# A change to a kernel

A Trainium2 kernel in raw Bass. Each change is traced through the code before it is run; then its result is given, and at the end why.

## The inputs

From the reference program:

~~~python
D_MODEL = 1024
BATCH = 1
SEQ = 256
DEPTH = 1
DEC_BATCH = 1
DEC_SEQ = 64
PAST_LEN = 256
CHUNK = 64
EPS = 1e-6
GDN_HEADS = 4
GDN_DK = 128
GDN_DV = 128
CONV_W = 4
GDN_QK = GDN_HEADS * GDN_DK
GDN_VW = GDN_HEADS * GDN_DV
CONV_DIM = 2 * GDN_QK + GDN_VW
MLA_HEADS = 4
Q_RANK = 384
KV_RANK = 256
NOPE_DIM = 128
ROPE_DIM = 64
V_DIM = 128
QK_DIM = NOPE_DIM + ROPE_DIM
ROPE_THETA = 10000.0
Q_BLOCK = 128
MIX_WIDTH = GDN_VW + MLA_HEADS * V_DIM
IN_WIDTH = CONV_DIM + GDN_VW + 2 * GDN_HEADS + Q_RANK + KV_RANK + ROPE_DIM
N_MEM = 256
MEM_HEADS = 4
MEM_HEAD_DIM = 128
N_EXPERTS = 32
TOP_K = 4
D_FF = D_MODEL
SWIGLU_ALPHA = 1.702
SWIGLU_LIMIT = 7.0
MOE_BLOCK = 128
kernel_name = 'hybrid_gdn_mla_memxattn_moe_stream_step'
F32 = jnp.float32
~~~

The reference program's inputs, by name, type and shape:

~~~text
x_prompt: float32 [1, 256, 1024]
x_sample: float32 [1, 64, 1024]
cache_kv_latent: float32 [1, 1, 256, 256]
cache_k_rope: float32 [1, 1, 256, 64]
state_gdn: float32 [1, 1, 4, 128, 128]
state_conv: float32 [1, 1, 3, 1536]
cache_mem_k: float32 [1, 1, 256, 4, 128]
cache_mem_v: float32 [1, 1, 256, 4, 128]
mem_prompt: float32 [1, 256, 1024]
norm_mix: float32 [1, 1024]
w_in: float32 [1, 1024, 2760]
conv_w: float32 [1, 4, 1536]
a_log: float32 [1, 4]
dt_bias: float32 [1, 4]
gdn_norm: float32 [1, 128]
q_a_norm: float32 [1, 384]
w_qb: float32 [1, 384, 768]
kv_a_norm: float32 [1, 256]
w_kvb: float32 [1, 256, 1024]
q_norm: float32 [1, 192]
k_nope_norm: float32 [1, 128]
k_rope_norm: float32 [1, 64]
w_out: float32 [1, 1024, 1024]
norm_mem: float32 [1, 1024]
mem_norm: float32 [1, 1024]
w_mq: float32 [1, 1024, 512]
w_mk: float32 [1, 1024, 512]
w_mv: float32 [1, 1024, 512]
mq_norm: float32 [1, 128]
mk_norm: float32 [1, 128]
w_mo: float32 [1, 512, 1024]
norm_ffn: float32 [1, 1024]
w_router: float32 [1, 1024, 32]
b_router: float32 [1, 32]
w_gu: float32 [1, 32, 1024, 2048]
b_gu: float32 [1, 32, 2048]
w_down: float32 [1, 32, 1024, 1024]
b_down: float32 [1, 32, 1024]
~~~

## The kernel

This version passes the check below. Parts that the changes do not touch are left out, as marked.

~~~python
from contextlib import ExitStack
import numpy as np
import concourse.bass as bass
from concourse import mybir
F32 = mybir.dt.float32
BF16 = mybir.dt.bfloat16
I32 = mybir.dt.int32
ALU = mybir.AluOpType
ACT = mybir.ActivationFunctionType
AX = mybir.AxisListType.X
P = 128
D = 1024
KD = D // P
SEQ, DEC, PAST = 256, 64, 256
T = SEQ + DEC
TB = (T + P - 1) // P
# ... lines 17 to 29 left out
E, TOPK, FF = 32, 4, 1024
# ... lines 31 to 56 left out
    half = ROPE // 2
# ... lines 58 to 70 left out
def trunk_kernel(nc, x_prompt, x_sample, cache_kv_latent, cache_k_rope, state_gdn, state_conv, cache_mem_k,
# ... lines 72 to 76 left out
    with ctx:
# ... lines 78 to 80 left out
        def sem(name):
            if name not in sems:
                sems[name] = ctx.enter_context(nc.semaphore(name))
            return sems[name]
        ONCE = {
            "tensor": ["ab_tr", "gcum_mm", "gbc_mm", "qm_mm", "rank_mm", "cnt_mm", "gt_tr", "start_mm",
                       "list_mm"],
            "scalar": ["bexp_ready", "egc_ready", "kpe_ev", "gt_ev"],
# ... lines 89 to 94 left out
        def at(name):
            engine = next(engine for engine in ONCE if name in ONCE[engine])
            return sem(engine + "_events"), ONCE[engine].index(name) + 1
# ... lines 98 to 101 left out
        V, KV = VK[:, 0:8192], VK[:, 8192:12288]
        KT = KV[:, 2816:4096]
        RH = sb("small_weights", 6912)
        R, HM = RH[:, 0:4352], RH[:, 4352:6912]
        X = sb("x", TB * D)
# ... lines 107 to 111 left out
        PS = [ctx.enter_context(nc.psum_tensor(f"bank{i}", [P, 512], F32)) for i in range(8)]
# ... lines 113 to 152 left out
        x3 = X[:, :].rearrange("p (b d) -> p b d", b=TB)
# ... lines 154 to 167 left out
        GROUPS = [(0, 4), (4, 8), (8, 10)]
# ... lines 169 to 173 left out
        MT, KQ = units(3840, W), units(4480, W)
        TT2 = W[:, 5120:6400].rearrange("p (n a i) -> p n a i", n=NU2, a=2)
        pinv = units(6400, W)
        wT = W[:, 7040:8320].rearrange("p (s n i) -> p s n i", s=2, n=NU2)
        squares_junk = XS[:, 1536:2304]
        rope_tmp = XS[:, 2304:2816]
        vtok = XS[:, 0:1280].rearrange("p (n d) -> p n d", n=NU2)
        vnew = XS[:, 1280:1536].rearrange("p (u d) -> p u d", u=2)
        ebc = XS[:, 1536:2816].rearrange("p (s n i) -> p s n i", s=2, n=NU2)
        g2, decT, decB = units(3912, V), units(5192, V), units(5832, V)
        cqT = V[:, 2608:3568].rearrange("p (k t) -> p k t", k=3)
        latT = HM[:, 1280:2432].rearrange("p (k t) -> p k t", k=2)
        kT = W[:, 16512:18816].rearrange("p (h t) -> p h t", h=H)
        vk = W[:, 18816:21376].rearrange("p (b n) -> p b n", b=5)
        qTn = W[:, 21376:22656].rearrange("p (h t) -> p h t", h=H)
        qTr = W[0:ROPE, 22656:23936].rearrange("p (h t) -> p h t", h=H)
        kpeT = W[0:ROPE, 23936:24512]
        gstate = X[:, 0:1024].rearrange("p (s n) -> p s n", s=2)
        qraw = X[:, 1024:1792]
        lat_past = X[:, 1792:2304].rearrange("p (b n) -> p b n", b=2)
        kpe_past = X[:, 2304:2432].rearrange("p (b n) -> p b n", b=2)
        otok = X[:, 2432:2688].rearrange("p (u d) -> p u d", u=2)
        gts, beta, gcum, egc, kds = (SM[:, 200 + NU2 * i:200 + NU2 * (i + 1)] for i in range(5))
        t10a, t10b = SM[:, 250:260], SM[:, 260:270]
        eal = SM[:, 270:274]
        st = SM[:, 344:364]
        ssq = SM[:, 364:376]
        eglast = SM[:, 380:400].rearrange("p (s n) -> p s n", s=2)
        amx = SM[:, 400:402]
        asum = SM[:, 402:404]
        arec = SM[:, 404:406]
        lat_ss = SM[:, 408:417].rearrange("p (n b) -> p n b", n=3)
        lat_junk = [W[:, 22208:22592], W[:, 24320:24576], W[:, 22144:22208]]
        head_ss = SM[:, 432:480].rearrange("p (n h) -> p n h", h=H)
        prob = R[:, 1024:1664].rearrange("p (u n) -> p u n", u=2)
        probT = R[:, 1664:2432].rearrange("p (u n) -> p u n", u=2)
        om = V[:, 6272:7552].rearrange("p (h t) -> p h t", h=H)
        qmT = R[:, 2432:3712].rearrange("p (h t) -> p h t", h=H)
        cs_out = W[0:3, 13312:16384].rearrange("p (s n) -> p s n", s=2)
        wmq_sb = W[:, 0:4096].rearrange("p (k n) -> p k n", k=KD)
        wmo_sb = W[:, 4096:8192].rearrange("p (k n) -> p k n", k=4)
        xT = XS[:, 0:KD * T].rearrange("p (k t) -> p k t", k=KD)
        xsq = R[:, 3712:4352].rearrange("p (u t) -> p u t", u=2)
        qsq = V[:, 0:1280].rearrange("p (h t) -> p h t", h=H)
        qvar = V[:, 1280:2560].rearrange("p (h t) -> p h t", h=H)
        eps2 = R[:, 3712:4032]
# ... lines 220 to 225 stand in the diff
        def fixed(e):
            return [tile_at(TILES * e + t) for t in range(TILES)]
        def turned(i, c):
            return [(ap, name, i * (16 * TURN * TILES // SLOTN) + count)
                    for ap, name, count in (tile_at(TILES * (1 + c) + t) for t in range(TILES))]
        def extra(j):
            return [(slot_sb[t], f"ld_slot{t}", j * 16 + 16 * (TILES * E // SLOTN + 1)) for t in range(TILES)]
        xparts = V[:, 0:4608].bitcast(BF16).rearrange("p (b s d) -> p b s d", b=TB, s=3)
        bdn = V[0:E, 4608:5632]
        wr_sb = V[:, 5632:5888].rearrange("p (k n) -> p k n", k=KD)
        gateT = R[0:E, 1960:2344]
        slotT = R[:, 1024:1024 + TB * P]
        xgT = R[:, 1408:1920].rearrange("p (k t) -> p k t", k=KD)
        gt_sb, sig_sb, up_sb = XS[:, 0:512], XS[:, 512:1024], XS[:, 1024:1536]
        act_sb = XS[:, 1536:2048]
        actT = XS[:, 2048:2560].rearrange("p (k t) -> p k t", k=4)
        y_sb = XS[:, 2560:3072]
        sel = R[0:96, 1920:1952].bitcast(BF16)
        gcur = R[:, 1952:1955]
        gate = KT[:, 0:96].rearrange("p (b e) -> p b e", b=TB)
        rpos = KT[:, 256:355].rearrange("p (b e) -> p b e", b=TB)
        mask = KT[:, 356:452].rearrange("p (b e) -> p b e", b=TB)
        lg = KT[:, 452:560].rearrange("p (b e) -> p b e", b=TB)
        mrep = KT[:, 560:668].rearrange("p (b e) -> p b e", b=TB)
        top8 = KT[:, 668:692].rearrange("p (b e) -> p b e", b=TB)
        rep8 = KT[:, 692:716].rearrange("p (b e) -> p b e", b=TB)
        S = KT[:, 716:908].bitcast(BF16).rearrange("p (b a s) -> p b a s", b=TB, a=2)
        id3 = KT[0:96, 908:925].bitcast(BF16)
        identb = KT[:, 1212:1276].bitcast(BF16)
        cnt, tot, start = KT[0:E, 988:989], KT[0:E, 989:990], KT[0:E, 990:991]
        flags, pos4 = KT[0:E, 992:996], KT[0:E, 996:1000]
        hot = KT[0:E, 1000:1128].rearrange("p (b s) -> p b s", b=XTRA)
        xlist = KT[:, 1128:1200].bitcast(I32)
        ntop = KT[:, 1200:1203]
        gsum = KT[:, 1203:1206]
        def bcast(ap, shape, *axes):
            for a in axes:
                ap = ap.unsqueeze(a)
            return ap.broadcast_to(shape)
        def pieces(f):
            return [(upad[:, f, 0:SEQ], 0, SEQ), (upad[:, f, SEQ + 3:SEQ + 3 + DEC], SEQ, DEC)]
        kraws = [X[:, 1024:1536], W[:, 6400:6912]]
        def half(s):
            return slice(CH * s, CH * s + CH)
        def chunk(c):
            return slice(c * CH, (c + 1) * CH) if c < 4 else slice(SEQ + 3, SEQ + 3 + CH)
# ... lines 272 to 337 left out
        def _(sp):
# ... lines 339 to 344 left out
            load(x3[:, 0:2, :], b_major(x_prompt[0]), "ld_x")
            load(x3[0:DEC, 2, :], x_sample[0], "ld_x")
# ... lines 347 to 397 left out
            load(x3[:, 0:2, :], b_major(x_prompt[0]), "ld_x")
            load(x3[0:DEC, 2, :], x_sample[0], "ld_x")
# ... lines 400 to 423 left out
            load(bdn, b_down[0], "ld_wr")
# ... lines 425 to 431 left out
            def refill(n, i):
                sp.wait_ge(sem("tile_used"), i * (TURN * TILES) + (n - SLOTN + 1))
                dst, name, _ = tile_at(n)
                sp.dma_start(dst, tile_rows(bass.ds(i * TURN + n // TILES, 1), n % TILES, False)).then_inc(sem(name), 16)
            with sp.Fori(0, (E - 2) // TURN) as i:
                for n in range(SLOTN, SLOTN + TURN * TILES):
                    refill(n, i)
            for n in range(SLOTN + (E - 2) // TURN * TURN * TILES, E * TILES):
# ... lines 440 to 444 left out
            def store_rows(b):
                rows = P if b < 2 else DEC
                dst = yp[0][b * P:b * P + rows, :] if b < 2 else ys[0]
                sp.dma_start(dst, x3[0:rows, b, :]).then_inc(sem("st_out"), 16)
            for n in range(2 * TB):
# ... lines 450 to 453 left out
                sp.dma_start(dst[:, c:c + 512], x3[0:rows, b, c:c + 512]).then_inc(sem("st_out"), 16)
            with sp.If(n_extra > 0):
                with sp.Fori(0, n_extra) as j:
# ... lines 457 to 467 left out
        def _(pool):
# ... lines 469 to 489 left out
            for b in range(TB):
                pool.wait_ge(sem("x3_sq"), b + 1)
                v = ssq[:, 8 + b:9 + b]
                pool.tensor_scalar(v, v, 1.0 / D, EPS, ALU.mult, ALU.add).then_inc(sem("x3_rstd"), 1)
# ... lines 494 to 496 left out
        def _(act):
# ... lines 498 to 512 left out
            for b in range(TB):
                if b:
                    act.wait_ge(sem("row_sq"), b)
                squares(x3, b, b, x_junk, "row_sq")
# ... lines 517 to 562 left out
            def evacuate(pos):
# ... lines 564 to 575 left out
                elif kind == "vt":
                    n0, n1 = GROUPS[i]
                    m = run(vtok[:, n0:n1, :], src[:, 0:P * (n1 - n0)].rearrange("p (n d) -> p n d", d=HD))
# ... lines 579 to 634 left out
            def keys_by_token(g):
                n0, n1 = GROUPS[g]
                act.wait_ge(sem("kt_mm"), g + 1)
                run(ktok[:, n0:n1, :], PS[PB[g]][:, 0:P * (n1 - n0)].rearrange("p (n d) -> p n d", d=HD)).then_inc(sem("kt_ev"), 1)
            def first_transposed(g):
                n0, n1 = GROUPS[g]
                act.wait_ge(sem("t0_tr"), g + 1)
                run(TT2[:, n0:n1, 0, :], PS[PB[g]][:, 0:CH * (n1 - n0)].rearrange("p (n i) -> p n i", i=CH))\
                    .then_inc(sem("kt_ev"), 1)
            def level_product(l, g):
                n0, n1 = GROUPS[g]
# ... lines 646 to 648 left out
                run(pinv[:, n0:n1, :], PS[PB[g]][:, 0:CH * (n1 - n0)].rearrange("p (n i) -> p n i", i=CH)).then_inc(sem("p_ev"), 1)
            def state_weights(g):
                n0, n1 = GROUPS[g]
                act.wait_ge(sem("w_mm"), g + 1)
                for s, banks in enumerate((PB, QB)):
                    m = run(wT[:, s, n0:n1, :], PS[banks[g]][:, 0:CH * (n1 - n0)].rearrange("p (n i) -> p n i", i=CH))
# ... lines 655 to 826 left out
            def square_rows(b):
                act.wait_ge(sem("x3_add"), 2 * b + 2)
                act.activation(xs3[:, b, :], x3[:, b, :], ACT.Square, accum_out=ssq[:, 8 + b:9 + b]).then_inc(sem("x3_sq"), 1)
# ... lines 830 to 860 left out
            run(gateT, PS[3][0:E, 0:384]).then_inc(mark("gt_ev"), 1)
            def sigmoid(it):
                act.wait_ge(sem("gt_ready"), it + 1)
                run(sig_sb, gt_sb, ACT.Sigmoid, scale=ALPHA).then_inc(sem("sig_ready"), 1)
            def copies(it):
                for i in range(2):
                    act.wait_ge(sem("actT_tr"), it * 2 + i + 1)
                    run(actT[:, 2 * i:2 * i + 2, :], PS[2 - 2 * i][:, 0:256].rearrange("p (k t) -> p k t", k=2))\
                        .then_inc(sem("actT_ev"), 1)
                act.wait_ge(sem("tile_used"), it * TILES + TILES)
# ... lines 871 to 873 left out
            with act.Fori(1, E) as it:
                sigmoid(it)
                copies(it)
            act.wait_ge(*at("list_ready"))
            n_extra = act.value_load(xlist[0:1, 2 * LIST:2 * LIST + 1], min_val=0, max_val=LIST - 1)
            with act.If(n_extra > 0):
                with act.Fori(0, n_extra) as j:
# ... lines 881 to 883 left out
        def _(pe):
            def mm(out, lhsT, rhs, start=True, stop=True):
                return pe.matmul(out, lhsT, rhs, start=start, stop=stop)
# ... lines 887 to 933 left out
            def project(pos, k0, k1, between=None):
# ... lines 935 to 949 left out
                if kind == "vt":
                    n0, n1 = GROUPS[i]
                    pe.wait_ge(sem("silu_done"), NU)
                    for n in range(n0, n1):
# ... lines 954 to 1004 left out
            def key_products(g):
                n0, n1 = GROUPS[g]
# ... lines 1007 to 1010 left out
                for n in range(n0, n1):
# ... lines 1012 to 1016 left out
            def keys_by_token(g):
                n0, n1 = GROUPS[g]
# ... lines 1019 to 1023 left out
                for n in range(n0, n1):
# ... lines 1025 to 1027 left out
            def first_transposed(g):
                n0, n1 = GROUPS[g]
                pe.wait_ge(sem("tt0"), g + 1)
                pe.wait_ge(sem("kt_ev"), g + 1)
                for n in range(n0, n1):
# ... lines 1033 to 1035 left out
            def level_product(l, g):
                n0, n1 = GROUPS[g]
# ... lines 1038 to 1042 left out
                for n in range(n0, n1):
# ... lines 1044 to 1046 left out
            def level_update(l, g):
                n0, n1 = GROUPS[g]
# ... lines 1049 to 1051 left out
                for n in range(n0, n1):
# ... lines 1053 to 1057 left out
            def state_weights(g):
                n0, n1 = GROUPS[g]
                pe.wait_ge(*at("kneg_ready"))
                pe.wait_ge(sem("tt_ev"), 3 * (len(LEVELS) - 2) + g + 1)
                for n in range(n0, n1):
# ... lines 1063 to 1291 left out
            def conv_states_and_x(n):
# ... lines 1293 to 1311 left out
                if XT_AT <= n < XT_AT + KD:
# ... lines 1313 to 1319 left out
                    for b in range(TB):
                        rows = P if b < 2 else DEC
                        m = tr(PS[6 + k % 2][:, b * P:b * P + rows], x3[0:rows, b, k * P:(k + 1) * P])
# ... lines 1323 to 1372 left out
            def rows_feature_major(b):
                rows = P if b < 2 else DEC
                for half in range(2):
                    pe.wait_ge(sem("x3_add"), 2 * b + 1 + half)
                    for k in range(4):
                        m = tr(PS[6 + half][:, k * P:k * P + rows], x3[0:rows, b, (4 * half + k) * P:(4 * half + k + 1) * P])
                    m.then_inc(sem("blk_tr"), 1)
            def x_and_mem_out(n):
                if X2_AT <= n < X2_AT + 2 * TB:
                    i = n - X2_AT
                    b, half = i // 2, i % 2
                    rows = P if b < 2 else DEC
                    if i < 2:
                        pe.wait_ge(sem("qm_step"), 4 - i)
                    else:
                        pe.wait_ge(sem("x2_ev"), i - 1)
                    for k in range(4):
                        m = tr(PS[6 + half][0:rows, k * P:(k + 1) * P], xT[:, 4 * half + k, b * P:b * P + rows])
                    m.then_inc(sem("blk_tr"), 1)
                if n in MO_AT:
                    mem_out(*MO_AT[n])
                if n == X3T_AT:
                    rows_feature_major(0)
            pe.wait_ge(sem("ld_vcache"), 16)
            pe.wait_ge(sem("km_ev"), 4)
            pe.wait_ge(sem("mk_ev"), 4)
            attention("mem", mem_units, x_and_mem_out)
            def router(b):
                rows = P if b < 2 else DEC
                pe.wait_ge(sem("x3_ev"), 2 * b + 2)
                for k in range(KD):
                    m = mm(PS[b][0:rows, 0:E], hT[:, k, b * P:b * P + rows], wr_sb[:, k, :], k == 0, k == KD - 1)
                m.then_inc(sem("lg_mm"), 1)
            rows_feature_major(1)
            mem_out_pair()
            pe.wait_ge(*at("wr_ready"))
            router(0)
            router(1)
            rows_feature_major(2)
            router(2)
            def ranks(b, a):
                return mm(PS[3][:, b * E:(b + 1) * E], ustrict if a == b else ones, mask[:, a, :], a == 0, a == b)
            def counts(b):
                return mm(PS[0][0:E, 0:1], mask[:, b, :], ones[:, 0:1], b == 0, b == TB - 1)
            pe.wait_ge(*at("mask01_ready"))
            for b, a in ((0, 0), (1, 0), (1, 1), (2, 0), (2, 1)):
                ranks(b, a)
            for b in range(2):
                counts(b)
            pe.wait_ge(*at("mask_ready"))
            ranks(2, 2).then_inc(mark("rank_mm"), 1)
            counts(2).then_inc(mark("cnt_mm"), 1)
            def gates_by_expert():
                pe.wait_ge(*at("gate_ready"))
# ... lines 1427 to 1447 stand in the diff
                for a in range(XTRA):
                    mm(PS[3][0:1, LIST:2 * LIST], CO[0:E, C_EV + 1 + a:C_EV + 2 + a], hot[:, a, :], a == 0, a == XTRA - 1)
                mm(PS[3][0:1, 2 * LIST:2 * LIST + 1], ones[0:E, 0:1], tot).then_inc(mark("list_mm"), 1)
            def between_first(k):
                if k == 1:
# ... lines 1453 to 1466 stand in the diff
                    if len(passes) > 1:
                        pe.wait_ge(sem("parts_ready"), blocks[-1] + 1)
                    for k in range(KD):
                        for b in blocks:
                            for s in range(3):
                                first = b == 0 and s == 0 and (k == 0 or len(passes) == 1)
                                last = b == TB - 1 and s == 2 and (k == KD - 1 or len(passes) == 1)
                                m = mm(PS[4][:, k * SLOTS:(k + 1) * SLOTS], xparts[:, b, s, k * P:(k + 1) * P],
                                       S[:, b, 0, :], first, last)
                m.then_inc(sem("gather_mm"), 1)
                for b in range(TB):
                    m = pe.transpose(PS[5][:, 64 * b:64 * b + 64].bitcast(BF16), S[:, b, :, :].rearrange("p a s -> p (a s)"), identb)
                m.then_inc(sem("slots_tr"), 1)
            def gate_up(it, tiles, before=None, between=None):
                pe.wait_ge(sem("sel_ready"), it + 1)
                for g in range(2):
                    for half in range(2):
                        c = g * FF + half * 512
                        m = mm(PS[g][64 * half:64 * half + 64, :], sel, b3[:, c:c + 512], True, False)
                m.then_inc(sem("bias_mm"), 1)
                def part(k, g):
                    for half in range(2):
                        c = g * FF + half * 512
                        m = mm(PS[g][64 * half:64 * half + 64, :], xgT[:, k, :],
                               tiles[k // 2][0][:, 2 * FF * (k % 2) + c:2 * FF * (k % 2) + c + 512], False, k == KD - 1)
                    return m
                for k in range(KD - 2):
                    if k % 2 == 0:
                        pe.wait_ge(sem(tiles[k // 2][1]), tiles[k // 2][2])
                    part(k, 0)
                    m = part(k, 1)
                    if k % 2:
                        m.then_inc(sem("tile_used"), 1)
                    if before is not None and k in (1, 3, 5):
                        scatter(before, k // 2)
                    if between is not None:
                        between(k)
                pe.wait_ge(sem(tiles[GT - 1][1]), tiles[GT - 1][2])
                for k in (KD - 2, KD - 1):
                    m = part(k, 0)
                m.then_inc(sem("gate_mm"), 1)
                for k in (KD - 2, KD - 1):
                    m = part(k, 1)
                m.then_inc(sem("tile_used"), 1)
                if between is not None:
                    between(KD - 2)
            def down(it, tiles):
                pe.wait_ge(sem("act_ready"), it * 2 + 2)
                for j in range(4):
                    rows = act_sb.rearrange("p (t i) -> p i t", i=4)
                    m = tr(PS[2 - 2 * (j // 2)][:, (j % 2) * P:(j % 2 + 1) * P], rows[:, j, :])
                    if j % 2:
                        m.then_inc(sem("actT_tr"), 1)
                for n in range(2):
                    pe.wait_ge(sem("actT_ev"), it * 2 + 1)
                    pe.wait_ge(sem(tiles[GT + n][1]), tiles[GT + n][2])
                    for k in range(4):
                        if k == 2:
                            pe.wait_ge(sem("actT_ev"), it * 2 + 2)
                        for half in range(2):
                            m = mm(PS[3][64 * half:64 * half + 64, :], actT[:, k, 64 * n:64 * n + 64],
                                   tiles[GT + n][0][:, FF * k + 512 * half:FF * k + 512 * half + 512],
                                   n == 0 and k == 0, n == 1 and k == 3)
                    m.then_inc(sem("tile_used"), 1)
            def scatter(it, b, bank=6, free=None):
                if b == 0:
                    pe.wait_ge(sem("y_ev"), it + 1)
                    pe.wait_ge(sem("slotT_ready"), it + 1)
                pe.wait_ge(sem("acc_done"), it * (2 * TB) + (2 * (b if free is None else free) + 1))
                for half in range(2):
                    part = slice(64 * half, 64 * half + 64)
                    mm(PS[bank + half][:, :], slotT[part, b * P:(b + 1) * P], y_sb[part, :])\
                        .then_inc(sem("scat_mm"), 1)
            pe.wait_ge(sem("x3_part"), 2 * TB)
            gather(0, ((0, 1), (2,)))
# ... lines 1542 to 1548 stand in the diff
            def expert(it, tiles):
                pe.wait_ge(sem("xg_ready"), it + 1)
# ... lines 1551 to 1561 stand in the diff
            n_extra = pe.value_load(xlist[0:1, 2 * LIST:2 * LIST + 1], min_val=0, max_val=LIST - 1)
            with pe.If(n_extra > 0):
                with pe.Fori(0, n_extra) as j:
                    gather(j + (E + 1))
                    pe.wait_ge(sem("xg_ready"), j + (E + 2))
                    gate_up(j + E, extra(j))
                    down(j + E, extra(j))
                    for b in range(TB):
                        scatter(j + E, b)
        @block.vector
        def _(dve):
            steps = [0]
            def link(ins):
                steps[0] += 1
                ins.then_inc(sem("dve_step"), 1)
                dve.wait_ge(sem("dve_step"), steps[0])
            def tt(out, a, b, op):
                return dve.tensor_tensor(out, a, b, op)
            def ts(out, a, s1, s2=None, op0=ALU.mult, op1=None):
                if op1 is None:
                    return dve.tensor_scalar(out, a, s1, None, op0)
                return dve.tensor_scalar(out, a, s1, s2, op0, op1)
            roots = [0]
            def rooted(ins):
                roots[0] += 1
                ins.then_inc(sem("var_ready"), 1)
                dve.wait_ge(sem("root_ready"), roots[0])
            def rstd(dst, sums, n):
                rooted(ts(dst, sums, 1.0 / n, EPS, ALU.mult, ALU.add))
            def head_norm(x, sq, rows, heads, width, gain=None):
                s = st[0:rows, 0:heads]
                link(tt(sq, x, x, ALU.mult))
                link(dve.tensor_reduce(s, sq, AX, ALU.add))
                rstd(s, s, width)
                last = tt(x, x, bcast(s, [rows, heads, width], 2), ALU.mult)
                if gain is not None:
                    link(last)
                    last = tt(x, x, bcast(gain, [rows, heads, width], 1), ALU.mult)
                return last
            scaled = [0]
            def scale_heads(x, rows, width, gain=None):
                n = HEAD_NORMS.index(scaled[0])
                scaled[0] += 1
                heads = x.shape[1]
                s = head_ss[0:rows, n % 12, 0:heads]
                rstd(s, s, width)
                last = tt(x, x, bcast(s, [rows, heads, width], 2), ALU.mult)
# ... lines 1609 to 1612 left out
            def rope(x, c, s, t):
# ... lines 1614 to 1620 left out
                return tt(x2, t[2], t[3], ALU.add)
            dve.memset(x3[DEC:P, 2, :], 0.0).then_inc(sem("xpad"), 1)
# ... lines 1623 to 1627 left out
            for b in range(TB):
                ts(xs3[:, b, :], x3[:, b, :], ssq[:, b:b + 1]).then_inc(sem("row_scaled"), 1)
# ... lines 1630 to 1645 left out
            def convolve(i):
# ... lines 1647 to 1654 left out
                for j in range(1, CW):
                    m = dve.scalar_tensor_tensor(out, upad[:, f, j:j + CU], convw[:, f, 3 + j:4 + j], out, ALU.mult, ALU.add)
# ... lines 1657 to 1667 left out
            def gates_in():
                dve.wait_ge(*at("bexp_ready"))
                dve.wait_ge(sem("ld_gn"), 144)
                for s in range(2):
                    m = tt(by_chunk(t10a[half(s), :]), PS[7][half(s), 0:8 * NC].rearrange("p (c a) -> p c a", c=NC)[:, :, s:H:2],
                           bcast(g_dt[half(s), s:H:2], [CH, NC, 2], 1), ALU.add)
                    link(m)
                dve.scalar_tensor_tensor(t10b, t10a, -1.0, t10a, ALU.mult, ALU.max).then_inc(mark("sp_abs"), 1)
            def gate_values():
                link(ts(beta, beta, 1.0, None, ALU.add))
                dve.reciprocal(beta, beta)
                dve.wait_ge(sem("sp_act"), 2)
                link(dve.scalar_tensor_tensor(gts, t10a, 0.0, t10b, ALU.max, ALU.add))
# ... lines 1681 to 1706 left out
            def key_products(g):
                n0, n1 = GROUPS[g]
                some = [P, n1 - n0, CH]
# ... lines 1710 to 1712 left out
                src = PS[QB[g]][:, 0:P * (n1 - n0)].rearrange("p (n a i) -> p n a i", a=2, i=CH)
                link(tt(MT[:, n0:n1, :], src[:, :, 1, :], decB[:, n0:n1, :], ALU.mult))
                tt(KQ[:, n0:n1, :], src[:, :, 0, :], decT[:, n0:n1, :], ALU.mult).then_inc(sem("kq_ev"), 1)
                link(tt(cmasks[0][:, n0:n1, :], MT[:, n0:n1, :], bcast(lvl_masks[:, 0, :], some, 1), ALU.mult))
                tt(TT2[:, n0:n1, 1, :], bcast(eye2, some, 1), cmasks[0][:, n0:n1, :], ALU.subtract).then_inc(sem("tt0"), 1)
# ... lines 1718 to 1723 left out
            def level_update(l, g):
                n0, n1 = GROUPS[g]
# ... lines 1726 to 1730 left out
                t = TT2[:, n0:n1, :, :].rearrange("p n a i -> p (n a i)")
                tt(t, t, PS[QB[g]][:, 0:P * (n1 - n0)], ALU.subtract).then_inc(sem("tt_ev"), 1)
# ... lines 1733 to 1779 left out
            def scan_b(c):
# ... lines 1781 to 1786 left out
                for h in range(H):
                    g = gstate[:, s, h * P:(h + 1) * P]
                    u, half_ = h // 2, h % 2
                    m = dve.scalar_tensor_tensor(g, g, eglast[:, half_, 2 * c + u:2 * c + u + 1], PS[5 + half_][:, u * P:(u + 1) * P],
                                                 ALU.mult, ALU.add)
# ... lines 1792 to 1860 left out
            def attention(tag, units, scale, after=None):
                for n in range(len(units) + 3):
                    if n < len(units):
# ... lines 1864 to 1868 left out
                        if masked:
                            link(tt(sc[:, nkeys - P:nkeys], sc[:, nkeys - P:nkeys], amask, ALU.add))
# ... lines 1871 to 1890 left out
            def x2_add(k):
                dve.wait_ge(sem("x2_mm"), k + 1)
                tt(xT[:, k, :], xT[:, k, :], PS[k % 2][:, 0:T], ALU.add).then_inc(sem("x2_add"), 1)
# ... lines 1894 to 1911 left out
            dve.memset(x3[DEC:P, 2, :], 0.0).then_inc(sem("xpad"), 1)
# ... lines 1913 to 1917 left out
            ts(eps2, PS[6][:, 0:T], EPS / D, EPS * EPS, ALU.mult, ALU.add).then_inc(mark("eps_ready"), 1)
            dve.wait_ge(*at("eps_ready"))
            for h in range(H):
                dve.wait_ge(sem("x2_ss"), KD + h + 1)
                dve.scalar_tensor_tensor(qvar[:, h, :], PS[(0, 1, 7, 6)[h]][:, 0:T], 1.0 / HD, eps2, ALU.mult, ALU.add)\
# ... lines 1923 to 1927 left out
            def x2_rows(i):
# ... lines 1929 to 1933 left out
                dve.tensor_copy(x3[0:rows, b, 512 * half:512 * half + 512], PS[6 + half][0:rows, :])\
                    .then_inc(sem("x2_ev"), 1)
            def x3_add(i):
# ... lines 1937 to 1940 left out
                xx = x3[0:rows, b, 512 * half:512 * half + 512]
                r0 = 64 * half if b == 2 else 0
                tt(xx, xx, PS[6 + half][r0:r0 + rows, :], ALU.add).then_inc(sem("x3_add"), 1)
            def x3_scale(b):
                dve.wait_ge(sem("x3_rstd"), 2 * b + 2)
                ts(xs3[:, b, :].rearrange("p (m i t) -> p m i t", i=2, t=P), x3[:, b, :].rearrange("p (m t i) -> p m i t", t=P, i=2),
# ... lines 1947 to 1953 left out
            def first_blocks(n):
                if X2_AT <= n < X2_AT + 2 * TB:
                    x2_rows(n - X2_AT)
                if n in MO_AT:
                    b, half = MO_AT[n]
                    x3_add(2 * b + half)
# ... lines 1960 to 1970 left out
            dve.memset(rpos, -1.0)
            dve.memset(KT[0:96, 908:925], 0.0)
            dve.memset(lg[:, :, E:E + 4], BIG)
            dve.memset(rep8[:, :, 4:8], BIG)
            dve.tensor_copy(identb, ident)
            link(dve.memset(xlist, 0))
            dve.tensor_copy(id3[:, 0:E], CO[0:96, C_E3:C_E3 + E])
            x3_add(4)
            x3_rest(1)
            x3_add(5)
            def top_k(b):
                rows = P if b < 2 else DEC
                dve.wait_ge(sem("lg_mm"), b + 1)
                dve.wait_ge(sem("x3_rstd"), 2 * b + 2)
                link(dve.scalar_tensor_tensor(lg[0:rows, b, 0:E], PS[b][0:rows, 0:E], ssq[0:rows, 8 + b:9 + b],
                                              g_router[0:rows, :], ALU.mult, ALU.add))
                link(dve.max(top8[0:rows, b, :], lg[0:rows, b, 0:E]))
                dve.tensor_copy(rep8[0:rows, b, 0:TOPK], top8[0:rows, b, 0:TOPK])
                m = ts(ntop[0:rows, b:b + 1], top8[0:rows, b, 0:1], -1.0)
                link(m)
                link(dve.match_replace(mrep[0:rows, b, :], rep8[0:rows, b, :], lg[0:rows, b, :], NEG))
                link(tt(mask[0:rows, b, :], mrep[0:rows, b, 0:E], lg[0:rows, b, 0:E], ALU.not_equal))
            top_k(0)
            last_part(1)
            top_k(1)
            dve.memset(KT[:, 1205:1206], 0.0).then_inc(mark("mask01_ready"), 1)
            x3_scale(2)
            top_k(2)
            dve.memset(KT[:, 1206:1207], 0.0).then_inc(mark("mask_ready"), 1)
            dve.memset(KT[:, 1207:1208], 0.0).then_inc(mark("top_ready"), 1)
            x3_rest(2)
            dve.wait_ge(*at("rank_mm"))
            r = rpos[:, :, 0:E]
            link(dve.scalar_tensor_tensor(r, PS[3][:, 0:96].rearrange("p (b e) -> p b e", b=TB), 1.0, mask,
                                          ALU.add, ALU.mult))
            link(ts(r, r, 1.0, None, ALU.subtract))
            dve.wait_ge(*at("cnt_mm"))
            link(dve.tensor_copy(cnt, PS[0][0:E, 0:1]))
            link(ts(flags, CO[0:E, C_TH:C_TH + XTRA], cnt, None, ALU.is_lt))
            dve.tensor_reduce(tot, flags, AX, ALU.add).then_inc(mark("tot_ready"), 1)
            def gates():
                dve.wait_ge(sem("gate_exp"), TB)
                link(tt(gate, gate, mask, ALU.mult))
                for b in range(TB):
                    rows = P if b < 2 else DEC
                    link(dve.tensor_reduce(gsum[0:rows, b:b + 1], gate[0:rows, b, :], AX, ALU.add))
# ... lines 2017 to 2029 stand in the diff
                link(ts(pos4, CO[0:E, C_EV + 1:C_EV + 1 + XTRA], start, -1.0, ALU.add, ALU.add))
                sh = [E, XTRA, LIST]
                link(tt(hot, bcast(iota[0:E, 0:LIST], sh, 1), bcast(pos4, sh, 2), ALU.is_equal))
                tt(hot, hot, bcast(flags, sh, 2), ALU.mult).then_inc(mark("hot_ready"), 1)
            def extra_list():
                dve.wait_ge(*at("list_mm"))
                dve.tensor_copy(xlist[0:1, 0:2 * LIST + 1], PS[3][0:1, 0:2 * LIST + 1]).then_inc(mark("list_ready"), 1)
            def slots(e, first):
                sh = [P, TB, 2, SLOTS]
                rank = rpos[:, :, bass.ds(e, 1)]
                io = iota[:, 0:SLOTS] if first is None else iota[:, bass.ds(first, SLOTS)]
                tt(S, bcast(io, sh, 1, 1), bcast(rank, sh, 3), ALU.is_equal).then_inc(sem("slots_ready"), 1)
            def select(e):
                dve.tensor_copy(sel, id3[:, bass.ds(e, 1)].broadcast_to([96, SLOTS])).then_inc(sem("sel_ready"), 1)
            def rows_in(g):
                dve.wait_ge(sem("gather_mm"), g + 1)
                tt(xgT, PS[4][:, :].rearrange("p (k t) -> p k t", k=KD), bcast(c_ffn2, [P, KD, SLOTS], 2), ALU.mult)\
                    .then_inc(sem("xg_ready"), 1)
            def rows_back(g):
                dve.wait_ge(sem("slots_tr"), g + 1)
                dve.tensor_copy(slotT, PS[5][:, 0:TB * 64].bitcast(BF16)).then_inc(sem("slotT_ready"), 1)
            def activations(it):
                dve.wait_ge(sem("gate_mm"), it + 1)
                ts(gt_sb, PS[0][:, :], LIMIT, None, ALU.min).then_inc(sem("gt_ready"), 1)
                dve.wait_ge(sem("tile_used"), it * TILES + GT)
                ts(up_sb, PS[1][:, :], LIMIT, -LIMIT, ALU.min, ALU.max)
                dve.wait_ge(sem("sig_ready"), it + 1)
                tt(sig_sb, gt_sb, sig_sb, ALU.mult).then_inc(sem("act_ready"), 1)
                dve.wait_ge(sem("act_ready"), it * 2 + 1)
                dve.scalar_tensor_tensor(act_sb, up_sb, 1.0, sig_sb, ALU.add, ALU.mult).then_inc(sem("act_ready"), 1)
            def accumulate(it, e, second=6):
                dve.tensor_copy(gcur, gate[:, :, bass.ds(e, 1)].rearrange("p b a -> p (b a)")).then_inc(sem("gcur_ready"), 1)
                dve.wait_ge(sem("gcur_ready"), it + 1)
                for n in range(2 * TB):
                    b, half = n // 2, n % 2
                    rows = P if b < 2 else DEC
                    dve.wait_ge(sem("scat_mm"), it * (2 * TB) + (n + 1))
                    xx = x3[0:rows, b, 512 * half:512 * half + 512]
                    bank = (second if b == 1 else 6) + half
                    dve.scalar_tensor_tensor(xx, PS[bank][0:rows, :], gcur[0:rows, b:b + 1], xx, ALU.mult, ALU.add)\
                        .then_inc(sem("acc_done"), 1)
            slots(0, None)
            select(0)
            last_part(2)
            gates()
            rows_in(0)
# ... lines 2076 to 2097 stand in the diff
            with dve.If(n_extra > 0):
                dve.wait_ge(sem("st_out"), 16 * (2 * TB))
                with dve.Fori(0, n_extra) as j:
                    e = dve.value_load(xlist[0:1, bass.ds(j, 1)], min_val=0, max_val=E - 1)
                    part = dve.value_load(xlist[0:1, bass.ds(j + LIST, 1)], min_val=1, max_val=XTRA)
                    dve.wait_ge(sem("slots_tr"), j + (E + 1))
                    slots(e, part * SLOTS)
                    dve.wait_ge(sem("bias_mm"), j + E)
                    select(e)
                    rows_in(j + (E + 1))
                    rows_back(j + (E + 1))
                    activations(j + E)
                    accumulate(j + E, e)
                    dve.wait_ge(sem("acc_done"), j * (2 * TB) + ((E + 1) * (2 * TB) + 1))
            dve.memset(KT[:, 1210:1211], 0.0).then_inc(mark("y_final"), 1)
_INS = ['x_prompt', 'x_sample', 'cache_kv_latent', 'cache_k_rope', 'state_gdn', 'state_conv', 'cache_mem_k',
        'cache_mem_v', 'mem_prompt', 'norm_mix', 'w_in', 'conv_w', 'a_log', 'dt_bias', 'gdn_norm', 'q_a_norm',
        'w_qb', 'kv_a_norm', 'w_kvb', 'q_norm', 'k_nope_norm', 'k_rope_norm', 'w_out', 'norm_mem', 'mem_norm',
        'w_mq', 'w_mk', 'w_mv', 'mq_norm', 'mk_norm', 'w_mo', 'norm_ffn', 'w_router', 'b_router', 'w_gu', 'b_gu',
        'w_down', 'b_down']
_OUTS = [(1, SEQ, D), (1, DEC, D), (1, 1, SEQ, KV_RANK), (1, 1, SEQ, ROPE), (1, 1, H, HD, HD), (1, 1, 3, CONV_DIM),
         (1, 1, NMEM, H, HD), (1, 1, NMEM, H, HD), (1, 1, DEC, KV_RANK), (1, 1, DEC, ROPE), (1, 1, H, HD, HD),
         (1, 1, 3, CONV_DIM)]
def kernel(**inputs):
    import concourse.bacc as bacc
    from concourse.bass_utils import run_bass_kernel_spmd
    nc = bacc.Bacc("TRN2", target_bir_lowering=False, num_devices=1)
    arrays, args = {}, []
    for name in _INS:
        a = np.ascontiguousarray(inputs[name])
        arrays[f"in_{name}"] = a
        args.append(nc.dram_tensor(f"in_{name}", a.shape, F32, kind="ExternalInput").ap())
    arrays["in_consts"] = constants()
    args.append(nc.dram_tensor("in_consts", (P, C_N), F32, kind="ExternalInput").ap())
    for i, shape in enumerate(_OUTS):
        args.append(nc.dram_tensor(f"out_{i}", shape, F32, kind="ExternalOutput").ap())
    trunk_kernel(nc, *args)
    r = run_bass_kernel_spmd(nc, [arrays], core_ids=[0])
    return tuple(r.results[0][f"out_{i}"] for i in range(len(_OUTS)))
~~~

## The check

Each version is built for the chip and then run in the instruction-level simulator with its race detector on. The run must end, and the outputs must be finite and agree with the reference within bounds. A version can fail by a data race, a semaphore race, a deadlock, NaN or inf, wrong values, a read of memory that it has not written, or a refusal by the build. The simulator fills memory that was never written with NaN and refuses most reads of bytes that still belong to an earlier tile.

## Change 1, to the kernel above

~~~diff
--- before.py
+++ after.py
@@ -220,6 +220,7 @@
         braw = X[0:96, 0:2048]
         b3 = R[0:96, 0:1024].bitcast(BF16)
         GT, TILES, SLOTN, TURN = 4, 6, 8, 4
+        LATE = E - 1 - 2 * TB
         slot_sb = [W[:, 4 * FF * n:4 * FF * (n + 1)] for n in range(6)] + [VK[:, 5888:9984], RH[:, 2816:6912]]
         def tile_at(n):
             return slot_sb[n % SLOTN], f"ld_slot{n % SLOTN}", 16 * (n // SLOTN + 1)
@@ -1427,21 +1428,16 @@
                 for b in range(TB):
                     m = tr(PS[3][0:E, b * P:(b + 1) * P], gate[:, b, :])
                 m.then_inc(mark("gt_tr"), 1)
-            def down_bias(n0, n1):
-                if n0 == 0:
-                    pe.wait_ge(*at("gt_ev"))
-                    pe.wait_ge(sem("slotT_ready"), 1)
-                for n in range(n0, n1):
-                    b, half = n // 2, n % 2
-                    rows = P if b < 2 else DEC
-                    if n >= 4:
-                        pe.wait_ge(sem("y0_add"), n - 3)
-                    mm(PS[4 + n % 4][0:rows, :], gateT[:, b * P:b * P + rows], bdn[:, 512 * half:512 * half + 512])\
-                        .then_inc(sem("y0_mm"), 1)
+            def down_bias(n):
+                b, half = n // 2, n % 2
+                rows = P if b < 2 else DEC
+                mm(PS[4][0:rows, :], gateT[:, b * P:b * P + rows], bdn[:, 512 * half:512 * half + 512])\
+                    .then_inc(sem("y0_mm"), 1)
             def extra_starts():
                 pe.wait_ge(*at("tot_ready"))
                 mm(PS[2][0:E, 8:9], ustrict[0:E, 0:E], tot).then_inc(mark("start_mm"), 1)
             def extra_list():
+                pe.wait_ge(*at("gt_ev"))
                 pe.wait_ge(*at("hot_ready"))
                 for a in range(XTRA):
                     mm(PS[3][0:1, 0:LIST], CO[0:E, C_EV:C_EV + 1], hot[:, a, :], a == 0, a == XTRA - 1)
@@ -1453,14 +1449,8 @@
                     gates_by_expert()
                 elif k == 2:
                     extra_starts()
-                elif k == 3:
-                    down_bias(0, 2)
-                elif k == 4:
-                    down_bias(2, 4)
                 elif k == 5:
                     extra_list()
-                elif k == 6:
-                    down_bias(4, 6)
             def gather(n, passes=((0, 1, 2),)):
                 pe.wait_ge(sem("slots_ready"), n + 1)
                 for blocks in passes:
@@ -1542,7 +1532,7 @@
             pe.wait_ge(sem("xg_ready"), 1)
             pe.wait_ge(sem("b3_step"), 6)
             gate_up(0, fixed(0), between=between_first)
-            pe.wait_ge(sem("y0_add"), 2 * TB)
+            pe.wait_ge(sem("slotT_ready"), 1)
             gather(1)
             pe.wait_ge(*at("list_ready"))
             down(0, fixed(0))
@@ -1551,11 +1541,19 @@
                 gate_up(it, tiles, it - 1)
                 gather(it + 1)
                 down(it, tiles)
-            with pe.Fori(0, (E - 2) // TURN) as i:
+            with pe.Fori(0, (LATE - 1) // TURN) as i:
                 for c in range(TURN):
                     expert(i * TURN + (1 + c), turned(i, c))
-            for e in range(1 + (E - 2) // TURN * TURN, E):
-                expert(e, fixed(e))
+            for e in range(LATE, E):
+                n = e - LATE
+                pe.wait_ge(sem("xg_ready"), e + 1)
+                if n < 2 * TB:
+                    down_bias(n)
+                gate_up(e, fixed(e), e - 1)
+                if n < 2 * TB:
+                    pe.wait_ge(sem("y0_add"), n + 1)
+                gather(e + 1)
+                down(e, fixed(e))
             scatter(E - 1, 0)
             scatter(E - 1, 1, bank=0, free=0)
             scatter(E - 1, 2, free=1)
@@ -2017,13 +2015,12 @@
                     link(dve.reciprocal(gsum[0:rows, b:b + 1], gsum[0:rows, b:b + 1]))
                     link(ts(gate[0:rows, b, :], gate[0:rows, b, :], gsum[0:rows, b:b + 1]))
                 dve.memset(KT[:, 1208:1209], 0.0).then_inc(mark("gate_ready"), 1)
-            def bias_rows(n0, n1):
-                for n in range(n0, n1):
-                    b, half = n // 2, n % 2
-                    rows = P if b < 2 else DEC
-                    dve.wait_ge(sem("y0_mm"), n + 1)
-                    xx = x3[0:rows, b, 512 * half:512 * half + 512]
-                    tt(xx, xx, PS[4 + n % 4][0:rows, :], ALU.add).then_inc(sem("y0_add"), 1)
+            def bias_rows(n):
+                b, half = n // 2, n % 2
+                rows = P if b < 2 else DEC
+                dve.wait_ge(sem("y0_mm"), n + 1)
+                xx = x3[0:rows, b, 512 * half:512 * half + 512]
+                tt(xx, xx, PS[4][0:rows, :], ALU.add).then_inc(sem("y0_add"), 1)
             def extra_starts():
                 dve.wait_ge(*at("start_mm"))
                 link(dve.tensor_copy(start, PS[2][0:E, 8:9]))
@@ -2076,22 +2073,30 @@
             rows_back(0)
             slots(1, None)
             extra_starts()
-            bias_rows(0, 4)
             extra_list()
-            bias_rows(4, 6)
             activations(0)
             select(1)
             rows_in(1)
-            dve.wait_ge(sem("y0_add"), 2 * TB)
+            dve.wait_ge(sem("x3_add"), 2 * TB)
             dve.memset(KT[:, 1209:1210], 0.0).then_inc(sem("acc_done"), 1)
-            with dve.Fori(1, E) as it:
+            def sums_of(it):
                 accumulate(it - 1, it - 1)
                 dve.wait_ge(sem("acc_done"), it * (2 * TB) + 1)
+            def next_expert(it):
                 rows_back(it)
                 slots(it + 1, None)
                 activations(it)
                 select(it + 1)
                 rows_in(it + 1)
+            with dve.Fori(1, LATE) as it:
+                sums_of(it)
+                next_expert(it)
+            for it in range(LATE, E):
+                sums_of(it)
+                if it - LATE < 2 * TB:
+                    bias_rows(it - LATE)
+                    dve.wait_ge(sem("y0_add"), it - LATE + 1)
+                next_expert(it)
             accumulate(E - 1, E - 1, second=0)
             dve.wait_ge(sem("acc_done"), E * (2 * TB) + 1)
             n_extra = dve.value_load(xlist[0:1, 2 * LIST:2 * LIST + 1], min_val=0, max_val=LIST - 1)
~~~

### Trace

1. The diff, hunk by hunk.
   - Adds `LATE = E - 1 - 2 * TB` = 32 - 1 - 6 = 25.
   - PE `down_bias(n)` now does one block-half into `PS[4]` instead of banks 4 to 7. Its waits on `gt_ev`, `slotT_ready` and `y0_add` go. `extra_list` gains the `gt_ev` wait.
   - `between_first` loses k == 3, 4 and 6.
   - Before `gather(1)`, the PE wait on `y0_add` 6 becomes `slotT_ready` 1.
   - The PE `Fori` covers fewer experts. The tail is `range(LATE, E)` with a bias product before `gate_up` and a `y0_add` wait before `gather`.
   - DVE `bias_rows(n)` handles one piece from `PS[4]`.
   - The DVE prologue drops both bias calls. The first `acc_done` increment now follows `x3_add` 6. The loop is split into `Fori(1, LATE)` and an unrolled 25..31.

2. Expert coverage on PE. `(LATE - 1) // TURN` = 24 // 4 = 6 trips. Trip 0 does experts 1..4, trip 3 does 13..16, trip 5 does 21..24. The tail does 25..31, so nothing is skipped or repeated. The DVE does 1..24 and then 25..31, and ACT keeps `Fori(1, E)`.

3. Do the tile counts still match at the seam? `turned(i, c)` adds 16\*24//8 = 48 per trip. Expert 24 is i=5, c=3: its first tile is tile_at(24), slot 0, count 64, plus 240 = 304. Directly, tile 144 gives 16\*(18+1) = 304. Expert 25 through `fixed(25)` starts at tile 150, slot 6, count 16\*(18+1) = 304; tile 151 is slot 7 with 304, and tile 152 is slot 0 with 320. SP refills wait on `tile_used`, whose six increments per expert are unchanged. The counts agree.

4. Is `gateT` safe to read at expert 25 and later? ACT writes it with `run(gateT, PS[3][0:E, 0:384])` and increments `gt_ev`. PE passes `pe.wait_ge(*at("gt_ev"))` in `extra_list`, at k == 5 of expert 0, ahead of every `down_bias`. Its place is R 1960..2344. The neighbours are slotT 1024..1408, xgT 1408..1920, sel 1920..1952 and gcur 1952..1955. Slot 7 starts at RH 2816. None reaches it.

5. Is `bdn` still intact late? It is V 4608..5632 on partitions 0..31. `xparts` ends at 4608, `wr_sb` starts at 5632, slot 6 is VK 5888..9984, and KT starts at 8192+2816 = 11008. Nothing printed overwrites it. Its load is on `ld_wr`. The producer side of `wr_ready`, which PE awaits before `router(0)`, is left out, but the diff does not move it. The new reads come later than the old ones.

6. Does `extra_list` still protect bank 3? `gates_by_expert` transposes into `PS[3]` and ACT reads that. The old wait was in `down_bias(0, 2)`. The moved wait comes before the first list matmul, so ACT has finished. `down(0)` still follows `list_ready`, which covers the DVE read of the list.

7. Before `gather(1)`: banks 4 and 5 are rewritten. `rows_in(0)` read bank 4, and PE had already waited `xg_ready` 1. `rows_back(0)` read bank 5, closed by `pe.wait_ge(sem("slotT_ready"), 1)`. With the bias products gone from expert 0, banks 4 to 7 have no other outstanding reader from that path.

8. Do banks 6 and 7 lose a guard? `scatter(0, 0)` needs `acc_done` 1. The last DVE reads before it are `x3_add(4)` and `x3_add(5)`. The new `dve.wait_ge(sem("x3_add"), 2 * TB)` precedes the incrementing memset, and six increments exist in total. Later transposes by `rows_feature_major(2)` into those banks are covered by the `x3_ev` 6 wait in `router(2)`. Closed.

9. Does `x3` lose a guard against its other readers? The first new writer is `accumulate(0, 0)`, after `scat_mm` 1. PE issued that after `x3_part` 6, `gather(0)` and expert 0. The instructions that `x3_part` counts are left out, yet the old bias add was ordered by that same PE wait. The last DVE write, `x3_add(5)`, is covered by the wait in step 8.

10. Bank 4 at expert 25, n = 0. PE waits `xg_ready` 26, so `rows_in(25)` has completed its read of `gather(25)`. `down_bias(0)` then writes bank 4 and sets `y0_mm` to 1. `gate_up(25)` writes banks 0 and 1, and its scatters write 6 and 7. DVE waits `y0_mm` 1 and reads bank 4, setting `y0_add` to 1. PE waits for that before `gather(26)`. Thus neither a write under a read nor a bank collision can occur. Expert 28 has n = 3 with waits of 4; expert 30 has n = 5 with waits of 6; expert 31 has n = 6 and neither side does a piece.

11. Can the two engines block each other? DVE at it=25 first runs `accumulate(24, 24)`, waiting for `scat_mm` 145..150. PE issues those scatters inside `gate_up(25, ..., 24)`, which has no wait on `y0_add`. `scatter(24, 0)` needs `acc_done` 145, and DVE already has 1 + 6\*24 = 145. Later ones need 147 and 149, supplied as the accumulation advances. `slotT_ready` 25 comes from `rows_back(24)`. `sel_ready` 26 comes from `select(25)`, issued at it=24. PE then waits `y0_add` 1 and next `slots_ready` 27, which DVE gives through `slots(26, None)` after the bias. DVE `activations(25)` needs `gate_mm` 26, issued before PE blocks. There is no cycle; it=31 works the same without the bias.

12. Expert 0 without its bias steps: PE needs `gate_ready`, `tot_ready` and `hot_ready`. DVE produces the first two before `rows_in(0)`, and the third in `extra_starts` after `start_mm` from k == 2. DVE `extra_list` waits `list_mm` from k == 5. Everything is in matching order, and `activations(0)` follows.

13. Same-engine hazard on `x3`. The Trainium skill's VectorE page warns that DRAIN alone does not make a read-after-write safe. `sums_of(25)` waits `acc_done` 151 = 1 + 150, so all accumulation writes landed before `bias_rows(0)` reads. Then `dve.wait_ge(sem("y0_add"), 1)` holds the next work until the bias write lands. Both directions are closed.

14. Could a wait on `y0_mm` or `y0_add` be met by a wrong increment? PE creates product n+1 only in the next expert, after waiting `y0_add` n+1, hence after DVE passed `y0_mm` n+1. DVE cannot add piece n+1 before that product. Each value has one possible source.

15. Accumulation bits in bank 4. By the skill's PSUM page, `first_mm` clears the bank over the written quadrants. `down_bias` is a single start-and-stop product of 128 or 64 rows. The following `gather` starts at b=0, s=0 for every k with 128 output rows, so bits left by the 64-row case do not mix in. The bias product is complete before that clear.

16. Values and shapes. n = 0..5 covers three blocks by two halves once each. Lhs is [32, rows], rhs [32, 512], output one full bank. The DVE add has one PSUM input and `x3` from partition 0. `gateT` still holds the normalised gates. Only the order of addition changes. Final stores: their waiting lines are left out, but the total `acc_done` sequence is unchanged and the last bias add, at it=30, precedes the final accumulation. The integer calls reach `slots(32)` and `select(32)`; `rpos` has 33 columns and `id3` 34, so they are in range.

17. Weighing: no fault follows from the printed lines. The riskiest new access is the bias product in `PS[4]` between two gathers, closed by the `xg_ready` e+1 wait before it and `pe.wait_ge(sem("y0_add"), n + 1)` after it. Remaining doubt lies in omitted lines that might name `y0_add` or overwrite `gateT` or `bdn`. The forecast is that the version passes.

Verdict before the run: it passes the check (chance of passing: 91 in 100).

### Result

The version passed the check.

## Why change 1 passed

A near version failed with a data race:

~~~text
PsumBankConflict: PSUM bank conflict (core 0): PE WRITE(bank3) and the earlier Activation READ(bank3) both use PSUM bank 3, partitions 0-31, and nothing orders them: the earlier instruction is Activation instruction #364 and engine PE is only synchronized with Activation instructions through #363.
Prior Instruction I-1255 : ACT Activation wait:S[tensor_events]>=7 out=[dt.float32@small_weights_set+1960:[[6912, 32], [1, 384]]] in=[dt.float32@bank3_set:[[512, 32], [1, 384]], 0, 1, 0] func=ActivationFunctionType.Copy  update:S[scalar_events]++1
[cut]
~~~

From that version to this one:

~~~diff
--- before.py
+++ after.py
@@ -1432,6 +1432,4 @@
                 b, half = n // 2, n % 2
                 rows = P if b < 2 else DEC
-                if n == 0:
-                    pe.wait_ge(*at("gt_ev"))
                 mm(PS[4][0:rows, :], gateT[:, b * P:b * P + rows], bdn[:, 512 * half:512 * half + 512])\
                     .then_inc(sem("y0_mm"), 1)
@@ -1440,4 +1438,5 @@
                 mm(PS[2][0:E, 8:9], ustrict[0:E, 0:E], tot).then_inc(mark("start_mm"), 1)
             def extra_list():
+                pe.wait_ge(*at("gt_ev"))
                 pe.wait_ge(*at("hot_ready"))
                 for a in range(XTRA):
~~~

The change could most easily have broken at bank 3. `gates_by_expert` transposes the gates into `PS[3]`, and ACT reads partitions 0-31 there in `run(gateT, PS[3][0:E, 0:384])`. `extra_list` then writes `PS[3][0:1, ...]`. Before the change, `down_bias(0, 2)` at k == 3 waited on `gt_ev`, so PE was ordered behind ACT before k == 5. With the bias products moved to experts 25 to 30, only `pe.wait_ge(*at("gt_ev"))` in `extra_list` does this in time. `hot_ready` comes from DVE work on `flags` and `start`, which does not depend on ACT's read.

The near version kept the wait in `down_bias` under `if n == 0:`, reached only at expert 25. Its message names a PE write and ACT's read of bank 3. That read waits `S[tensor_events]>=7`, which is `gt_tr`, and writes small_weights+1960, which is `gateT`. The PE instruction is not in the printed part; it is likely the first list product.

The rule comes from the message, and the Trainium skill's PSUM page agrees: two engines on one bank and quadrant must be ordered, even at different addresses. The moved wait also protects `gateT` for every later `down_bias`. Bank 4 is held by `xg_ready` before the bias product and `y0_add` before the next gather.

On a chip. No chip run of this version is shown, and a pass in the simulator leaves that open.

The trace in hindsight. The forecast was right. Step 6 decided it: it found that the wait removed from `down_bias(0, 2)` had also guarded bank 3, and that the moved wait precedes the first list product. Step 4 adds that the same wait covers `gateT`. Recounted: 6 trips reach expert 24, tile 150 is slot 6 at 304, `acc_done` is 145 and then 151, and `gather(26)` needs `slots_ready` 27. Steps 5, 9 and 16 rest partly on left-out lines (the producer of `wr_ready`, the makers of `x3_part`, the final stores); the pass settles those doubts for the simulator. Step 17 ranked bank 4 as riskiest, while the near version broke at bank 3.

To carry over. When work that carries a semaphore wait is moved later in a queue, list every access that the wait ordered, including another product that reuses the same PSUM bank and quadrant, and check that a wait still stands before the earliest of them.
